# A change to a kernel

A Trainium2 kernel in raw Bass. Each change is traced through the code before it is run; then its result is given, and at the end why.

## The inputs

From the reference program:

~~~python
D_MODEL = 1024
BATCH = 1
SEQ = 512
DEPTH = 1
N_META = 16
EPS = 1e-6
ATT_HEADS = 8
ATT_HEAD_DIM = 64
ATT_WIDTH = ATT_HEADS * ATT_HEAD_DIM
Q_BLOCK = 128
HGRN_HEADS = 8
HGRN_K = 128
HGRN_V = 128
HGRN_KEY_WIDTH = HGRN_HEADS * HGRN_K
HGRN_WIDTH = HGRN_HEADS * HGRN_V
HGRN_CHUNK = 64
N_GROUPS = 4
EXPERTS_PER_GROUP = 8
N_EXPERTS = N_GROUPS * EXPERTS_PER_GROUP
TOP_K = 2
EXPERT_FF = 512
MOE_BLOCK = 128
IN_SIZES = (ATT_WIDTH, ATT_WIDTH, ATT_WIDTH, ATT_HEADS, HGRN_KEY_WIDTH, HGRN_KEY_WIDTH, HGRN_WIDTH, HGRN_WIDTH, D_MODEL, D_MODEL)
IN_WIDTH = sum(IN_SIZES)
D_FF = 2816
FOURIER_GROUPS = 8
FOURIER_GROUP_DIM = 64
D_FOURIER = FOURIER_GROUPS * FOURIER_GROUP_DIM
D_SCONV = 512
SCONV_WIDTH = 3
DN_HEADS = 4
DN_HEAD_DIM = 128
D_DN = DN_HEADS * DN_HEAD_DIM
DN_CONV_WIDTH = 3
CHUNK = 64
N_BRANCH = 3
PROJ_SIZES = (D_FOURIER, 3 * D_SCONV, 3 * D_DN, D_DN, 2 * DN_HEADS, 2 * DN_HEADS, N_BRANCH * D_MODEL)
_drawn_inputs = setup_inputs
def setup_inputs(seed=0):
    out = dict(first_inputs(seed))
    for name, value in second_inputs(seed + 1).items():
        if name != "x":
            out[name + "_2"] = value
    return out
def setup_inputs(seed=0):
    import zlib
    import numpy as np
    out = dict(_drawn_inputs(seed))
    spreads = {}
    factors = {'hgrn_norm_w': 3.416, 'b_router_group': 6.093, 'b_router_expert': 4.662, 'dn_norm_2': 3.91}
    for name, (base, spread) in spreads.items():
        noise = np.random.default_rng([zlib.crc32(name.encode()), seed]).standard_normal(out[name].shape)
        drawn = base * np.exp(spread * noise) if base else spread * noise
        out[name] = jnp.asarray(drawn.astype(out[name].dtype))
    for name, factor in factors.items():
        out[name] = (out[name] * factor).astype(out[name].dtype)
    return out
~~~

## The kernel

This version passes the check below. Parts that the changes do not touch are left out, as marked.

~~~python
from contextlib import ExitStack
import numpy as np
import concourse.bass as bass
from concourse import mybir
F32 = mybir.dt.float32
F32R = mybir.dt.float32r
I32 = mybir.dt.int32
U32 = mybir.dt.uint32
ALU = mybir.AluOpType
ACT = mybir.ActivationFunctionType
AX = mybir.AxisListType.X
MUL, ADD, SUB, MAX = ALU.mult, ALU.add, ALU.subtract, ALU.max
D, NM, S, L = 1024, 16, 512, 528
# ... lines 14 to 34 left out
    at, n = {}, 0
    for name, w in widths.items():
        at[name] = n
# ... lines 38 to 86 left out
    def next(self):
        self.n += 1
        return self.sem
# ... lines 90 to 92 left out
    def at(self, n):
        return self.sem, self.base + n
    def last(self):
        return self.sem, self.base + self.n
class Signals:
    def __init__(self, nc):
        self.nc, self.idle, self.open, self.count = nc, {}, [], 0
    def take(self, engine, name):
        idle = self.idle.setdefault(engine, [])
        if idle:
            sem, base = idle.pop(0)
        else:
            self.count += 1
            sem, base = self.nc.alloc_semaphore(f"{engine}_{name}{self.count}"), 0
        s = Sig(sem, base, engine)
        self.open.append(s)
        return s
    def pe(self, name):
        return self.take("pe", name)
    def dve(self, name):
        return self.take("dve", name)
    def act(self, name):
        return self.take("act", name)
    def pool(self, name):
        return self.take("pool", name)
    def dma(self, name):
        return self.take("dma", name)
    def pdma(self, name):
        return self.take("pdma", name)
# ... lines 122 to 126 left out
class K:
    def __init__(self, nc, a, out):
        self.nc, self.a, self.out = nc, a, out
        self.P, self.V, self.A, self.G, self.SP = nc.tensor, nc.vector, nc.scalar, nc.gpsimd, nc.sync
        self.sig = Signals(nc)
        self.ps = nc.alloc_psum_tensor("ps", [128, 8, 512], F32).ap()
# ... lines 133 to 138 left out
        sb = self.sb
# ... lines 140 to 151 left out
    def sb(self, name, shape, dt=F32):
        return self.nc.alloc_sbuf_tensor(name, shape, dt).ap()
    def both(self, name, shape, st=None):
        at = -(-self.nc.sbuf_base // 32) * 32
        x = st.enter_context(self.nc.sbuf_tensor(name, shape, F32)).ap() if st else self.sb(name, shape)
        return x, self.nc.alloc_sbuf_tensor_at(name + "r", shape, F32R, offset=at).ap()
    def at(self, name, shape, offset, dt=F32):
        return self.nc.alloc_sbuf_tensor_at(name, shape, dt, offset=offset).ap()
# ... lines 160 to 162 left out
        return self.P.matmul(out, lhsT, rhs, start=start, stop=stop, skip_group_check=True)
    def tr(self, out, in_):
        n = in_.shape[0]
        return self.P.transpose(out, in_, self.ident[:n, :n])
# ... lines 167 to 172 left out
    def take(self, *banks):
        for value in dict.fromkeys(v for b in banks for v in self.until[b]):
            self.P.wait_ge(*value)
        for b in banks:
            self.until[b] = ()
    def give(self, banks, *values):
        for b in banks:
            self.until[b] = values
    def busy(self, b, n):
        self.take(b)
        for _ in range(n):
            self.mm(self.ps[:, b, 0:128], self.ones, self.ones, True, True)
    def pair(self, n=3):
        b = 2 * (self.turn % n)
        self.turn += 1
        self.take(b, b + 1)
# ... lines 189 to 295 left out
class Norm:
# ... lines 297 to 313 left out
    def sum_pe(self, m):
        k = self.k
        if m == 0:
            k.take(6, 7)
# ... lines 318 to 330 left out
    def gathered_pe(self, before=0, behind=0):
        k = self.k
        k.take(6, 7)
# ... lines 334 to 351 left out
        k.A.activation(rb, rb, ACT.Exp, scale=-0.5).then_inc(self.root.next(), 1)
# ... lines 353 to 365 left out
class Entry:
# ... lines 367 to 394 left out
    def sum_pe(self):
        k, b = self.k, 6 if self.r0 == 0 else 7
        banks = tuple(range(b, 8))
        k.take(*banks)
# ... lines 399 to 411 left out
        k.A.activation(rb, rb, ACT.Exp, scale=-0.5).then_inc(self.root.next(), 1)
class Split:
    def __init__(self, k, name):
        self.k, self.place, self.size, self.before = k, [], [], {}
# ... lines 416 to 428 left out
    def cast_act(self, i):
        if i < len(self.place):
            self.k.A.wait_ge(*self.k.there(self.place[i]))
            self.k.A.copy(self.halves(i)[0], self.part(i)).then_inc(self.cast.next(), 1)
# ... lines 433 to 442 left out
        self.before[i] = j
# ... lines 444 to 452 left out
class Parts:
    def __init__(self, k, name):
        self.k, self.high, self.low = k, k.sig.act("high" + name), k.sig.dve("low" + name)
    def high_act(self, src, h, *values, scale=1.0):
        after(self.k.A, *values)
        (self.k.A.copy(h, src) if scale == 1.0 else self.k.A.mul(h, src, scale)).then_inc(self.high.next(), 1)
# ... lines 459 to 505 left out
class Attention:
    TODO = [(p, j, q) for p in range(4) for j in range(2) for q in range(4)]
    def __init__(self, k, st, norm, parts, oaT):
        self.ahead = None
        self.k, self.norm, self.parts, self.oaT = k, norm, parts, oaT
        sb = lambda name, shape: st.enter_context(k.nc.sbuf_tensor(name, shape, F32)).ap()
# ... lines 512 to 514 left out
        self.prob, self.probT = sb("P", [128, 3, L]), sb("PT", [128, 3, 5, 128])
# ... lines 516 to 520 left out
        self.exp, self.turn_act, self.o_out = sig.act("exp"), sig.act("turn"), sig.act("o")
        self.gate_dve, self.ones_set, self.k_out = sig.dve("gate"), sig.dve("ones"), sig.dve("k")
        self.top, self.recip, self.prob_out, self.turn_dve = (sig.dve(n) for n in ("top", "recip", "prob", "turn"))
        self.vd, self.vd_out, self.vturn = k.sq[:, 1, :], sig.act("vd"), sig.pe("vturn")
# ... lines 525 to 528 left out
        self.bank = {}
# ... lines 530 to 536 left out
        k, P = self.k, self.k.P
# ... lines 538 to 555 left out
    def project_pe(self, p):
# ... lines 557 to 569 left out
        k.give((b, b + 1), self.vd_out.at(p + 1))
        self.bank["vturn", p] = b = k.pair()
        P = k.P
        P.wait_ge(*self.vd_out.at(p + 1))
        if p == 0:
            P.wait_ge(*k.ld_con.last())
        for m in range(4):
            k.tr(k.ps[:, b, 128 * m:128 * m + 128], self.vd[:, NM + 128 * m:NM + 128 * m + 128])
        k.tr(k.ps[0:NM, b + 1, 0:128], self.vd[:, 0:NM]).then_inc(self.vturn.next(), 1)
        k.give((b, b + 1), self.v_out.at(p + 1))
    def score_pe(self, n):
        k, P = self.k, self.k.P
# ... lines 582 to 594 left out
    def turn_pe(self, n):
        k, P = self.k, self.k.P
# ... lines 597 to 599 left out
        for m in range(q + 1):
            k.tr(k.ps[:, b, 128 * m:128 * m + 128], self.prob[:, u, NM + 128 * m:NM + 128 * m + 128])
        k.tr(k.ps[0:NM, b + 1, 0:128], self.prob[:, u, 0:NM]).then_inc(self.turned.next(), 1)
        k.give((b, b + 1), self.turn_dve.at(n + 1), self.turn_act.at(n + 1))
    def value_pe(self, n):
        k, P = self.k, self.k.P
# ... lines 606 to 608 left out
        P.wait_ge(*self.turn_act.at(n + 1))
        if n % 8 == 0:
            k.take(6)
# ... lines 612 to 618 left out
    def act(self):
        k, A = self.k, self.k.A
# ... lines 621 to 626 left out
        A.activation(f1, f1, ACT.Exp, scale=-1.0).then_inc(g.next(), 1)
        A.wait_ge(*g.last())
        A.activation(f1, f1, ACT.Ln, bias=1.0).then_inc(g.next(), 1)
        self.project_act(0)
        for n in range(len(self.TODO) + 2):
# ... lines 632 to 641 left out
            if 1 <= n <= len(self.TODO):
                m = n - 1
                A.wait_ge(*self.turned.at(m + 1))
                A.copy(self.probT[0:NM, m % 3, 0, :], k.ps[0:NM, self.bank["turn", m] + 1, 0:128]).then_inc(
                    self.turn_act.next(), 1)
            if n >= 2 and (n - 2) % 8 == 7:
                p = (n - 2) // 8
                A.wait_ge(*self.value.at(n - 1))
                A.copy(self.oaT[:, p, :], k.ps[:, 6, :]).then_inc(self.o_out.next(), 1)
    def score_view(self, b, q):
        return self.k.ps[:, b:b + 2, :].rearrange("p a c -> p (a c)")[:, 512 - NM - 128 * q:640]
    def project_act(self, p):
        k, A, i = self.k, self.k.A, p % 2
# ... lines 655 to 664 left out
        A.copy(two(self.vd), k.wide(self.bank["v", p])).then_inc(self.vd_out.next(), 1)
        b = self.bank["vturn", p]
        A.wait_ge(*self.vturn.at(p + 1))
        A.copy(self.va[:, i, 1:5, :].rearrange("p a c -> p (a c)"), k.ps[:, b, :])
        A.copy(self.va[0:NM, i, 0, :], k.ps[0:NM, b + 1, 0:128]).then_inc(self.v_out.next(), 1)
# ... lines 670 to 719 left out
        k, G = self.k, self.k.G
        G.wait_ge(*self.gate_dve.at(5))
        for p in range(4):
            if p >= 2:
                G.wait_ge(*self.value.at(8 * (p - 1)))
            G.dma_start(self.ka[64:65, p % 2], self.fx[2 * p:2 * p + 2, 2, :]).then_inc(self.c_row[p % 2].landing(), 16)
class Branch:
    def __init__(self, k, st, oaT):
        self.k, self.oaT = k, oaT
        self.gt = st.enter_context(k.nc.sbuf_tensor("gt", [128, 2, S], F32)).ap()
        sig = k.sig
        self.prod = sig.pe("bprod")
        self.sigm, self.mixed = sig.act("bsigm"), sig.dve("bmixed")
        self.part, self.chunk, self.bank = {}, {}, {}
    def load(self, W, m):
        k = self.k
        self.W = W
        self.part[m] = W.load(k.a["w_oa"][m, :, 0:1024])
        self.chunk[m] = k.loads
        k.load(k.a["w_oa"][m, :, 1024:1536], 512, self.prod.at(m + 1))
    def pe(self, m, pair):
        k, P = self.k, self.k.P
        wh, wl = self.W.halves_pe(self.part[m])
        self.bank["gate", m] = b = pair()
        for t in range(8):
            for p, (w, x) in enumerate(((wh, k.uh), (wh, k.ul), (wl, k.uh))):
                ins = k.mm(k.ps[:, b, :], w[t], x[:, t, NM:L], t == 0 and p == 0, t == 7 and p == 2)
            if t < 7:
                yield 1
        ins.then_inc(self.W.used.next(), 1)
        k.give((b, b + 1), self.sigm.at(m + 1))
        yield 1
        w = k.chunk(self.chunk[m])
        P.wait_ge(*k.there(self.chunk[m]))
        self.bank["prod", m] = b = pair()
        for t in range(4):
            ins = k.mm(k.ps[:, b, :], w[:, 128 * t:128 * t + 128], self.oaT[:, t, :], t == 0, t == 3)
            if t < 3:
                yield 1
        ins.then_inc(self.prod.next(), 1)
        k.give((b, b + 1), self.mixed.at(m + 1))
    def act(self, m):
        k, A, i = self.k, self.k.A, self.part[m]
        self.W.ahead_act(i)
        for _ in range(7):
            yield 1
        k.table(ACT.Tanh)
        A.wait_ge(*self.W.used.at(i + 1))
        A.activation(self.gt[:, m % 2, :], k.ps[:, self.bank["gate", m], :], ACT.Tanh,
                     scale=0.5).then_inc(self.sigm.next(), 1)
        for _ in range(4):
            yield 1
    def dve(self, m):
        k, V = self.k, self.k.V
        self.W.ahead_dve(self.part[m])
        for _ in range(11):
            yield 1
        V.wait_ge(*self.sigm.at(m + 1))
        V.wait_ge(*self.prod.at(m + 1))
        if m == 0:
            V.wait_ge(*k.spilled.last())
        V.scalar_tensor_tensor(out=k.hT[:, m, NM:L], in0=self.gt[:, m % 2, :], scalar=1.0,
                               in1=k.ps[:, self.bank["prod", m], :], op0=ADD, op1=MUL).then_inc(self.mixed.next(), 1)
class Fill:
    def __init__(self):
        self.rest = []
    def __call__(self, n):
        while n and self.rest:
            if next(self.rest[0], None) is None:
                self.rest.pop(0)
            n -= 1
def load_head(k, W, part, h):
    for n in "fqvg":
        x = "qfvg".index(n)
        part[n, h] = W.load(k.a["w_hg"][h, :, 1024 * x:1024 * x + 1024])
class Hgrn:
    def __init__(self, k, st, oh, branch, W, part, ahead):
        self.k, self.oh, self.branch, self.ahead = k, oh, branch, ahead
        sb = lambda name, shape: st.enter_context(k.nc.sbuf_tensor(name, shape, F32)).ap()
        self.q, self.g = sb("hq", [128, 2, S]), sb("hg", [128, 3, S])
# ... lines 800 to 806 stand in the diff
        sig = k.sig
        self.vd, self.vd_out, self.vturn = k.sq[:, 1, :], sig.act("hvd"), sig.pe("hvturn")
        self.lvl, self.diag = sig.pe("hlevel"), sig.pe("hdiag")
        self.kturn, self.kv, self.o_pe, self.sum = sig.pe("hkturn"), sig.pe("hkv"), sig.pe("ho"), sig.pe("hsum")
        self.lbe, self.q_out, self.f_sig, self.f_log = (sig.act(n) for n in ("hlb", "hq", "hfsig", "hflog"))
        self.v_out, self.g_sig, self.E_out, self.kd_exp = (sig.act(n) for n in ("hv", "hgsig", "hE", "hkdexp"))
        self.d_exp, self.kdt_out, self.o_sq, self.root = (sig.act(n) for n in ("hdexp", "hkdt", "hosq", "hroot"))
        self.lb, self.f_val, self.k_out = (sig.dve(n) for n in ("hlb", "hfval", "hk"))
        self.zero = sig.pool("hzero")
        self.b_out, self.qe_out, self.kd_sub, self.kd_out = (sig.dve(n) for n in ("hb", "hqe", "hkdsub", "hkd"))
        self.d_sub, self.K_out, self.Q_out = sig.dve("hdsub"), sig.dve("hK"), sig.dve("hQ")
        self.sc_out, self.dg_out, self.S_out, self.o_out = (sig.dve(n) for n in ("hsc", "hdg", "hS", "ho"))
        self.gn, self.fin, self.o_log = sig.dve("hgn"), sig.dve("hfin"), sig.act("holog")
        self.sigs = [self.fin, branch.mixed, branch.sigm, self.root]
        self.W, self.part = W, part
        self.bank = {}
        self.np = self.nr = 0
    def pair(self):
        b = 2 * (self.np % 2)
        self.np += 1
        self.k.take(b, b + 1)
        return b
    def row(self):
        b = 4 + self.nr % 2
        self.nr += 1
        self.k.take(b)
        return b
    def sp(self):
        k = self.k
        for h in range(10):
            if 0 < h < 8:
                load_head(k, self.W, self.part, h)
            for m in BESIDE[h]:
                self.branch.load(self.W, m)
    def pool(self):
        G = self.k.G
        G.memset(self.Kl, 0.0).then_inc(self.zero.next(), 1)
        G.memset(self.sc, 0.0).then_inc(self.zero.next(), 1)
    def pe(self):
        fill = Fill()
        for h in range(10):
            fill.rest += ([self.project_pe(h)] if h < 8 else []) + [self.branch.pe(m, self.pair) for m in BESIDE[h]]
            for n in range(8 if h else 0):
                if h < 9:
                    self.level_pe(h - 1, n)
                fill(STEPS[h][0])
                if h >= 2:
                    self.output_pe(h - 2, n)
                fill(STEPS[h][1])
            fill(1000)
    def product_pe(self, n, h, r0, free):
        k, W = self.k, self.W
        wh, wl = W.halves_pe(self.part[n, h])
        self.bank[n, h] = b = self.pair()
        for t in range(8):
# ... lines 862 to 885 stand in the diff
            P.wait_ge(*self.k_out.at(h + 1))
            self.bank["diag", h] = b = self.row()
            for c in range(4):
                ins = k.mm(k.ps[:, b, 128 * c:128 * c + 128], self.kk[:, i, NM + 128 * c:NM + 128 * c + 128],
                           self.q[:, i, 128 * c:128 * c + 128], True, True)
            ins.then_inc(self.diag.next(), 1)
            k.give((b,), self.dg_out.at(h + 1))
            return
        n = beat - 1
        self.bank["level", h, n] = b = self.row()
        P.wait_ge(*self.Q_out.at(7 * h + n + 1))
        for c in range(4):
            ins = k.mm(k.ps[:, b, 64 * c:64 * c + 64], self.Kl[:, n, 128 * c:128 * c + 128],
# ... lines 899 to 911 stand in the diff
            k.take(6, 7)
            P.wait_ge(*self.kdt_out.at(h + 1))
            k.mm(k.ps[:, 7, 0:128], self.kdt[0:NM, i, 0, :], self.vv[0:NM, i3, 0, :], True, True)
            for c in range(3):
                o = 128 * (c + 1)
                ins = k.mm(k.ps[:, 7, o:o + 128], self.kdt[:, i, c + 1, :], self.vv[:, i3, c + 1, :], True, True)
            ins.then_inc(self.kv.next(), 1)
        if 1 <= beat <= 4:
# ... lines 920 to 925 stand in the diff
            k.mm(dst, self.St[:, i, :], self.qe[:, i, 128 * c:128 * c + 128], False, True).then_inc(self.o_pe.next(), 1)
        if beat == 4:
            k.give((7,), self.S_out.at(4 * h + 4))
            k.give((6,), self.o_out.at(h + 1))
        if beat == 6:
            self.bank["sum", h] = b = self.row()
            P.wait_ge(*self.o_sq.at(h + 1))
            k.mm(k.ps[:, b, :], k.ones, k.sq[:, 0, 0:S], True, True).then_inc(self.sum.next(), 1)
            k.give((b,), self.o_log.at(h + 1))
    def act(self):
        A, lbv = self.k.A, self.lbv
        self.k.table(ACT.Exp)
        A.wait_ge(*self.lb.at(3))
        A.activation(lbv[:, 1, :], lbv[:, 1, :], ACT.Exp).then_inc(self.lbe.next(), 1)
        A.activation(lbv[:, 2, :], lbv[:, 2, :], ACT.Exp).then_inc(self.lbe.next(), 1)
        fill = Fill()
        for h in range(10):
            fill.rest += ([self.project_act(h)] if h < 8 else []) + [self.branch.act(m) for m in BESIDE[h]]
            for n in range(8 if h else 0):
                if h == 9 and n in (4, 5):
# ... lines 946 to 964 stand in the diff
    FUNC = {"f": ACT.Sigmoid, "g": ACT.Tanh}
    def project_act(self, h):
        k, A, i, i3 = self.k, self.k.A, h % 2, h % 3
        yield from self.product_act("f", h)
        A.activation(two(self.fs), k.wide(self.bank["f", h]), ACT.Sigmoid).then_inc(self.f_sig.next(), 1)
        yield 1
        self.W.ahead_act(self.part["q", h])
        yield 1
        yield 1
        k.table(ACT.Ln)
        A.wait_ge(*self.f_val.at(h + 1))
        A.activation(self.lf, self.fs, ACT.Ln).then_inc(self.f_log.next(), 1)
        k.table(ACT.Tanh)
        for _ in range(5):
            yield 1
        A.wait_ge(*self.W.used.at(self.part["q", h] + 1))
        A.mul(self.q[:, i, :], k.ps[:, self.bank["q", h], :], 128.0 ** -0.5).then_inc(self.q_out.next(), 1)
        yield 1
        yield from self.product_act("v", h)
        A.copy(two(self.vd), k.wide(self.bank["v", h])).then_inc(self.vd_out.next(), 1)
        yield 1
# ... lines 986 to 996 stand in the diff
            self.k.table(ACT.Exp)
        if n == 0:
            A.wait_ge(*self.b_out.at(h + 1))
            A.activation(self.E[:, i, :], self.bb[:, i, :], ACT.Exp).then_inc(self.E_out.next(), 1)
        if n < 7:
            d = self.dd[:, n % 2, :]
            A.wait_ge(*self.d_sub.at(14 * h + 2 * n + 2))
            A.activation(d, d, ACT.Exp).then_inc(self.d_exp.next(), 1)
        if n == 1:
            A.wait_ge(*self.kd_sub.at(2 * h + 2))
            A.activation(self.kd[:, i, :], self.kd[:, i, :], ACT.Exp).then_inc(self.kd_exp.next(), 1)
# ... lines 1008 to 1015 stand in the diff
            A.wait_ge(*self.o_out.at(h + 1))
            A.activation(k.sq[:, 0, 0:S], self.oo[:, i, :], ACT.Square).then_inc(self.o_sq.next(), 1)
    def root_act(self, h):
        k, A = self.k, self.k.A
        k.table(ACT.Ln)
        A.wait_ge(*self.sum.at(h + 1))
        if h:
            A.wait_ge(*self.fin.at(h))
        rb = k.rb[:, 0:S]
        A.activation(rb, k.ps[:, self.bank["sum", h], :], ACT.Ln, bias=k.eps[:, 0:1], scale=1.0 / 128).then_inc(
            self.o_log.next(), 1)
        A.wait_ge(*self.o_log.last())
        A.activation(rb, rb, ACT.Exp, scale=-0.5).then_inc(self.root.next(), 1)
    def dve(self):
        k, V = self.k, self.k.V
        l0, l1 = k.vec["lb"][:, 0:8], k.vec["lb"][:, 8:16]
        m, x0, x1 = (self.lbv[:, j, :] for j in range(3))
        lb = self.lb
        V.tensor_tensor(m, l0, l1, MAX).then_inc(lb.next(), 1)
        V.wait_ge(*lb.last())
        V.tensor_tensor(x0, l0, m, SUB).then_inc(lb.next(), 1)
        V.tensor_tensor(x1, l1, m, SUB).then_inc(lb.next(), 1)
        V.wait_ge(*self.lbe.at(2))
        V.tensor_tensor(x1, x0, x1, ADD).then_inc(lb.next(), 1)
        V.wait_ge(*lb.last())
        V.reciprocal(x1, x1).then_inc(lb.next(), 1)
        V.wait_ge(*lb.last())
        V.tensor_tensor(x0, x0, x1, MUL).then_inc(lb.next(), 1)
        V.wait_ge(*lb.last())
        V.tensor_scalar(self.omv, x0, -1.0, 1.0, MUL, ADD).then_inc(lb.next(), 1)
        V.tensor_scalar(self.hn, k.vec["hn"], 0.5, None, MUL).then_inc(lb.next(), 1)
        fill = Fill()
        for h in range(10):
            fill.rest += ([self.project_dve(h)] if h < 8 else []) + [self.branch.dve(m) for m in BESIDE[h]]
            for n in range(8 if h else 0):
                if h == 9 and n in (4, 5):
                    self.ahead.rest_dve(n - 4)
                if h < 9:
                    self.level_dve(h - 1, n)
                fill(STEPS[h][0])
                if h >= 2:
                    self.output_dve(h - 2, n)
                fill(STEPS[h][1])
            fill(1000)
    def project_dve(self, h):
        k, V, W, i = self.k, self.k.V, self.W, h % 2
        W.ahead_dve(self.part["f", h])
        for _ in range(7):
            yield 1
        V.wait_ge(*self.f_sig.at(h + 1))
        if h == 0:
            V.wait_ge(*self.lb.at(8))
        V.tensor_scalar(self.fs, self.fs, self.omv[:, h:h + 1], self.lbv[:, 1, h:h + 1], MUL, ADD).then_inc(
            self.f_val.next(), 1)
        V.wait_ge(*self.f_val.last())
        if h >= 2:
            V.wait_ge(*self.K_out.at(7 * (h - 1)))
        V.tensor_scalar(self.kk[:, i, :], self.fs, -1.0, 1.0, MUL, ADD).then_inc(self.k_out.next(), 1)
        yield 1
        W.ahead_dve(self.part["q", h])
        for _ in range(4):
            yield 1
        V.wait_ge(*self.f_log.at(h + 1))
        V.tensor_tensor_scan(self.bb[:, i, :], k.con["rst"], self.lf, 0.0, MUL, ADD).then_inc(self.b_out.next(), 1)
        for _ in range(4):
            yield 1
        for n in "vg":
            W.ahead_dve(self.part[n, h])
            for _ in range(8):
                yield 1
        yield 1
    def level_dve(self, h, n):
        k, V, i = self.k, self.k.V, h % 2
        bb, kd = self.bb[:, i, :], self.kd[:, i, :]
        hs = 64 >> n
        if n < 7:
            nb = S // (2 * hs)
            blocks = lambda x: x.rearrange("p (n x) -> p n x", n=nb)
            B, d3 = blocks(bb[:, NM:L]), blocks(self.dd[:, n % 2, :])
            ref = B[:, :, hs - 1:hs].to_broadcast([128, nb, hs])
# ... lines 1096 to 1099 left out
        if n == 0:
# ... lines 1101 to 1103 left out
            V.tensor_tensor(kd[:, NM:L].rearrange("p (c x) -> p c x", c=4),
                            late[:, :, 127:128].to_broadcast([128, 4, 128]), late, SUB).then_inc(self.kd_sub.next(), 1)
            V.tensor_tensor(kd[:, 0:NM], bb[:, NM - 1:NM].to_broadcast([128, NM]), bb[:, 0:NM], SUB).then_inc(
# ... lines 1107 to 1116 left out
        if n == 2:
            V.wait_ge(*self.kd_exp.at(h + 1))
            V.tensor_tensor(kd, kd, self.kk[:, i, :], MUL).then_inc(self.kd_out.next(), 1)
# ... lines 1120 to 1131 left out
        V.wait_ge(*(self.sc_out if n else self.dg_out).last())
# ... lines 1133 to 1137 left out
        ins.then_inc(self.sc_out.next(), 1)
    def output_dve(self, h, n):
        k, V, i, i3 = self.k, self.k.V, h % 2, h % 3
# ... lines 1141 to 1152 left out
        if n == 7:
            rb = k.rb[:, 0:S]
            V.wait_ge(*self.root.at(h + 1))
            V.scalar_tensor_tensor(out=rb, in0=self.g[:, i3, :], scalar=1.0, in1=rb, op0=ADD, op1=MUL).then_inc(
# ... lines 1157 to 1163 left out
        sb = lambda n: st.enter_context(k.nc.sbuf_tensor(n, [128, 8, S], F32R)).ap()
# ... lines 1165 to 1171 left out
        self.bank = {}
# ... lines 1173 to 1175 left out
        self.bank[i] = b = k.pair()
# ... lines 1177 to 1209 left out
        k, A, W = self.k, self.k.A, self.W
# ... lines 1211 to 1320 left out
class Route:
    def __init__(self, k, st, mix, nxt):
        self.k, self.mix, self.norm, self.nxt = k, mix, mix.nrm, nxt
        sb = lambda name, shape, dt=F32: st.enter_context(k.nc.sbuf_tensor(name, shape, dt)).ap()
# ... lines 1325 to 1353 left out
        self.bank = {}
    def pe(self):
        k, P = self.k, self.k.P
# ... lines 1357 to 1395 left out
    def row_pe(self, i):
        k = self.k
        self.bank["row", i] = b = k.pair()
        for x in range(8):
            ins = k.tr(k.ps[:, b + x // 4, 128 * (x % 4):128 * (x % 4) + 128],
# ... lines 1401 to 1404 left out
        A, ps, b = self.k.A, self.k.ps, self.bank["row", i]
# ... lines 1406 to 1409 left out
    def act(self):
        k, A = self.k, self.k.A
        self.norm.root_act()
        A.wait_ge(*self.tturn.at(1))
        A.copy(self.rt, k.ps[:, self.bank["lturn"] + 1, 0:4]).then_inc(self.rooted.next(), 1)
# ... lines 1415 to 1587 left out
class Experts:
# ... lines 1589 to 1591 left out
        sb = lambda name, shape, dt=F32: st.enter_context(k.nc.sbuf_tensor(name, shape, dt)).ap()
# ... lines 1593 to 1657 left out
    def to_pe(self, n):
        k, b, (q, m) = self.k, self.bank("to", n), divmod(n, 8)
        k.take(b)
# ... lines 1661 to 1667 left out
    def rows_pe(self, e):
        k, b = self.k, self.bank("x", e)
        k.take(b)
# ... lines 1671 to 1676 left out
    def product_pe(self, what, e, x, chunk, n, ready, used, *free):
        k, b = self.k, self.bank(what, e)
        k.take(b)
# ... lines 1680 to 1690 left out
    def turn_pe(self, e):
        k, b = self.k, self.bank("h", e)
        k.take(b)
# ... lines 1694 to 1699 left out
    def act(self):
        k, A = self.k, self.k.A
        self.rows_act(0)
        for e in range(NE + 1):
# ... lines 1704 to 1716 left out
            if e:
# ... lines 1718 to 1721 left out
                A.copy(self.yb[q % 2][p:p + 64, 0:512], k.ps[0:64, self.bank("out", e - 1), :]).then_inc(
                    self.y_act.next(), 1)
                if e > NE - 2:
                    A.wait_ge(*self.y_act.at(e))
                    A.copy(self.yh[q % 2][p:p + 64, 0:512], self.yb[q % 2][p:p + 64, 0:512]).then_inc(self.high.next(), 1)
                elif p:
                    A.wait_ge(*self.y_dve.at(e))
                    A.wait_ge(*self.y_act.at(e))
                    A.copy(self.yh[q % 2], self.yb[q % 2]).then_inc(self.high.next(), 1)
        self.ahead.cast_act(1)
        self.ahead.cast_act(2)
    def rows_act(self, e):
        k, A = self.k, self.k.A
# ... lines 1735 to 1737 left out
        A.copy(self.xT[:, e % 2].rearrange("p a c -> p (a c)"), k.ps[:, self.bank("x", e), :]).then_inc(
# ... lines 1739 to 1812 left out
class Overflow:
    def __init__(self, k, st, route):
        self.k, self.route, self.idx, self.ov = k, route, route.more, route.ov
        sb = lambda name, shape, dt=F32: st.enter_context(k.nc.sbuf_tensor(name, shape, dt)).ap()
# ... lines 1817 to 1862 left out
    def pe(self):
        k, P = self.k, self.k.P
        P.wait_ge(*self.got.at(16))
        for x in range(8):
            ins = k.tr(k.ps[:, 0, 64 * x:64 * x + 64], self.xg[:, 128 * x:128 * x + 128])
# ... lines 1868 to 1877 left out
        for x in range(4):
            ins = k.tr(k.ps[:, 3, 64 * x:64 * x + 64], self.hb[:, 1, 128 * x:128 * x + 128])
# ... lines 1880 to 1893 left out
        k, A = self.k, self.k.A
# ... lines 1895 to 1919 left out
class BlockEnd:
# ... lines 1921 to 1947 left out
    def meta_pe(self):
        k = self.k
        k.take(7)
# ... lines 1951 to 1956 left out
        k, A, rb = self.k, self.k.A, self.k.rb[:, 0:NM]
# ... lines 1958 to 1961 left out
        A.activation(rb, rb, ACT.Exp, scale=-0.5).then_inc(self.mroot.next(), 1)
    def act(self, added, W):
        k, A = self.k, self.k.A
        A.wait_ge(*self.small.at(6))
        A.copy(k.uh[:, :, 0:NM], self.um).then_inc(self.mhigh.next(), 1)
# ... lines 1967 to 2028 left out
    def sum_pe(self):
        k = self.k
        k.take(6)
# ... lines 2032 to 2040 left out
        k.A.activation(rb, rb, ACT.Exp, scale=-0.5).then_inc(self.root.next(), 1)
# ... lines 2042 to 2048 left out
        self.bank = b = k.pair(4)
# ... lines 2050 to 2058 left out
        k.A.activation(r, r, ACT.Exp, scale=-0.5).then_inc(self.rroot.next(), 1)
# ... lines 2060 to 2099 left out
class Ffn:
# ... lines 2101 to 2104 left out
        sb = lambda n, shape, dt=F32: st.enter_context(k.nc.sbuf_tensor(n + name, shape, dt)).ap()
# ... lines 2106 to 2118 left out
        self.bank = {}
# ... lines 2120 to 2142 left out
    def give(self, b, value):
        self.k.give((b, b + 1) if self.r0 == 0 else (b,), value)
# ... lines 2145 to 2161 left out
    def fourth_pe(self):
# ... lines 2163 to 2172 left out
        self.bank[3] = b = 6
        k.turn += 1
        for j in (1, 0):
            k.take(b + j)
# ... lines 2177 to 2182 left out
    def pe(self):
# ... lines 2184 to 2187 left out
        for g in range(3):
            nt = self.NT[g]
            for j in range(nt):
                for x in range(2):
# ... lines 2192 to 2195 left out
                    if r0 and i < 7:
                        b = 2 * i - 7
                        k.take(b)
# ... lines 2199 to 2313 left out
class Tail:
# ... lines 2315 to 2327 left out
        self.bank = {}
# ... lines 2329 to 2340 left out
    def product_pe(self, x, m):
# ... lines 2342 to 2345 left out
        k.take(b)
# ... lines 2347 to 2352 left out
    def pe(self):
# ... lines 2354 to 2360 left out
        k.take(6)
# ... lines 2362 to 2365 left out
        k.take(7)
# ... lines 2367 to 2380 left out
        k.A.activation(rb, rb, ACT.Exp, scale=-0.5).then_inc(self.root.next(), 1)
# ... lines 2382 to 2475 left out
class Decays:
    def __init__(self, k, st):
        self.k = k
        sb = lambda name, shape: st.enter_context(k.nc.sbuf_tensor(name, shape, F32)).ap()
# ... lines 2480 to 2489 left out
        self.bank = {}
    def pe1(self, W, i, xh, xl):
        k, P = self.k, self.k.P
# ... lines 2493 to 2496 left out
    def logits_pe(self):
        k, P = self.k, self.k.P
        self.bank["logit"] = b = 6
        k.take(6)
        P.wait_ge(*self.row_out.at(1))
        for n in range(NC2):
            ins = k.tr(k.ps[0:C2, b, 16 * n:16 * n + 16], self.bl[:, C2 * n:C2 * n + C2])
# ... lines 2504 to 2508 left out
        k, A, y = self.k, self.k.A, self.tmp[:, 1]
# ... lines 2510 to 2516 left out
        A.activation(y, y, ACT.Exp, scale=-1.0).then_inc(self.soft.next(), 1)
        A.wait_ge(*self.soft.last())
        A.activation(y, y, ACT.Ln, bias=1.0).then_inc(self.soft.next(), 1)
# ... lines 2520 to 2537 left out
    def pe2(self):
        k, P = self.k, self.k.P
        P.wait_ge(*self.g_out.at(1))
        self.bank["cums"] = b = 7
        k.take(7)
# ... lines 2543 to 2559 left out
        A = self.k.A
# ... lines 2561 to 2564 left out
class ConvFourier:
    def __init__(self, k, st, norm, gains, sc, fo, dec):
        self.k, self.norm, self.gains, self.sc, self.fo, self.dec = k, norm, gains, sc, fo, dec
        sb = lambda name, shape: st.enter_context(k.nc.sbuf_tensor(name, shape, F32)).ap()
# ... lines 2569 to 2579 left out
        self.sc_out, self.cs_out = sig.dve("csc"), sig.dve("ccs")
# ... lines 2581 to 2583 left out
        self.sigs = [self.sc_out, self.fo_out, self.parts.low, *dec.sigs]
        self.bank = {}
# ... lines 2586 to 2608 left out
        k, P, W, dec = self.k, self.k.P, self.W, self.dec
# ... lines 2610 to 2653 left out
    def act(self):
        k, A = self.k, self.k.A
        W = self.W
        for j in range(4):
# ... lines 2658 to 2662 left out
            A.copy(two(self.uf[:, i, 0:L]), k.wide(self.bank[j, 3])).then_inc(self.f_out.next(), 1)
            W.ahead_act(part[0])
            A.wait_ge(*W.used.at(part[0] + 1))
            if j >= 2:
                A.wait_ge(*self.sc_out.at(j - 1))
            A.copy(two(self.bt[:, i]), k.wide(self.bank[j, 0])).then_inc(self.b_out.next(), 1)
            W.ahead_act(part[1])
            A.wait_ge(*W.used.at(part[1] + 1))
            A.copy(two(self.ct[:, i]), k.wide(self.bank[j, 1])).then_inc(self.c_out.next(), 1)
# ... lines 2672 to 2684 left out
        for j in range(4):
# ... lines 2686 to 2688 left out
            A.copy(self.cq[:, j % 2, :], k.ps[:, self.bank["big", j] + 1, 0:LF]).then_inc(self.q_out.next(), 1)
    def dve(self):
# ... lines 2691 to 2695 left out
        for j in range(4):
# ... lines 2697 to 2731 left out
            V.tensor_tensor(self.sc[:, j, :], self.sc[:, j, :], rb, MUL).then_inc(self.sc_out.next(), 1)
# ... lines 2733 to 2764 left out
class Gates:
# ... lines 2766 to 2772 left out
        self.part, self.chunk, self.bank = {}, {}, {}
# ... lines 2774 to 2784 left out
        self.bank[what, m] = b = pair()
# ... lines 2786 to 2795 left out
        self.bank[what, m] = b = pair()
# ... lines 2797 to 2810 left out
        yield from self.out_pe("S", m, tiles(kt(w[:, 512:1024], 4), 4), self.sc, NM, pair, self.s_mul.at(m + 1))
        yield from self.gate_pe("d", m, pair, self.sigm.at(3 * m + 3))
    def act(self, m):
        k, A, W, gt = self.k, self.k.A, self.W, self.gt
        for j, what in enumerate("fs"):
            for _ in range(4):
                yield 1
            W.ahead_act(self.part[what, m])
            for _ in range(3):
# ... lines 2820 to 2826 left out
        for _ in range(8 + 4):
            yield 1
        W.ahead_act(self.part["d", m])
        for _ in range(3):
# ... lines 2831 to 2835 left out
    def dve(self, m):
        k, V, W, gt = self.k, self.k.V, self.W, self.gt
        mg = k.hT[:, m, NM:L]
        for what in "fs":
            for _ in range(5):
                yield 1
            W.ahead_dve(self.part[what, m])
            for _ in range(3):
                yield 1
        for _ in range(3):
# ... lines 2846 to 2851 left out
        for _ in range(4):
            yield 1
        V.wait_ge(*self.prod.at(2 * m + 2))
        V.scalar_tensor_tensor(out=gt[:, 1, :], in0=gt[:, 1, :], scalar=1.0, in1=k.ps[:, self.bank["S", m], :], op0=ADD,
                               op1=MUL).then_inc(self.s_mul.next(), 1)
# ... lines 2857 to 2859 left out
        for _ in range(5):
            yield 1
        W.ahead_dve(self.part["d", m])
        for _ in range(3):
            yield 1
    def pool(self, m):
        k, G = self.k, self.k.G
        for _ in range(31):
# ... lines 2868 to 2873 left out
class DeltaNet:
    def __init__(self, k, st, dn, dec, gates):
        self.k, self.dn, self.dec, self.gates = k, dn, dec, gates
        sb = lambda name, shape: st.enter_context(k.nc.sbuf_tensor(name, shape, F32)).ap()
# ... lines 2878 to 2913 left out
        self.weights, self.bank = {}, {}
# ... lines 2915 to 2927 left out
    def one(self):
        b = self.nb % 4
        self.nb += 1
        self.k.take(b)
        return b
    def pair(self):
# ... lines 2934 to 2936 left out
        self.k.take(b, b + 1)
        return b
    def beside(self):
        b = 4 + 2 * (self.ns % 2)
        self.ns += 1
        self.k.take(b, b + 1)
# ... lines 2943 to 2952 left out
    def at(self, x, d, n):
        return x[:, d, C2 * n:C2 * n + C2]
# ... lines 2955 to 2963 left out
        k, P = self.k, self.k.P
# ... lines 2965 to 2987 left out
        self.bank[n, h] = b = self.beside()
# ... lines 2989 to 3016 left out
    def prepare_pe(self, h, fill):
        k, P = self.k, self.k.P
        for y, n in enumerate("vk"):
            x = self.source(n, h)
            P.wait_ge(*(self.unit.at(2 * h + 1) if y else self.silu.at(3 * h + 3)))
            for g in range(2):
                self.bank["turn", h, y, g] = b = self.one()
                for c in range(3):
                    c0 = C2 * (3 * g + c)
                    ins = k.tr(k.ps[0:C2, b, 128 * c:128 * c + 128], x[:, c0:c0 + C2])
# ... lines 3027 to 3039 left out
    def decay_pe(self, h, fill):
        k, P, dec = self.k, self.k.P, self.dec
# ... lines 3042 to 3057 left out
        for d in range(2):
# ... lines 3059 to 3061 left out
            for n in range(NC2):
                ins = k.tr(self.part(b, n, C2), self.at(self.TT, d, n))
            ins.then_inc(self.turn0.next(), 1)
            k.give((b, b + 1), self.t_at(h, 0, d))
    def invert_pe(self, h, m, fill):
        k, P = self.k, self.k.P
# ... lines 3068 to 3085 left out
        for d in range(2 if m < 6 else 0):
# ... lines 3087 to 3090 left out
            for n in range(NC2):
                ins = k.tr(self.part(b, n, C2), self.at(self.TT, d, n))
# ... lines 3093 to 3095 left out
        k, P = self.k, self.k.P
# ... lines 3097 to 3111 left out
        k, P = self.k, self.k.P
# ... lines 3113 to 3144 left out
        k, P = self.k, self.k.P
# ... lines 3146 to 3151 left out
        k, A = self.k, self.k.A
# ... lines 3153 to 3170 left out
    def z_act(self, h):
        k, A, i = self.k, self.k.A, self.weights["z", h]
        for _ in range(4):
            yield 1
        self.W.ahead_act(i)
        for _ in range(3):
# ... lines 3177 to 3183 left out
    def row_act(self, n, h, x):
        k, A = self.k, self.k.A
        A.wait_ge(*self.W.used.at(self.weights[n, h] + 1))
        A.copy(two(self.xb[:, x, 1:L + 1]), k.wide(self.bank[n, h])).then_inc(self.x_out.next(), 1)
# ... lines 3188 to 3196 left out
        k, A = self.k, self.k.A
# ... lines 3198 to 3203 left out
        A.activation(k.rb, k.rb, ACT.Exp, scale=-0.5).then_inc(self.root.next(), 1)
    def project_act(self, h):
        k, A, W = self.k, self.k.A, self.W
        late = 4 if h else 0
        for _ in range(late):
            yield 1
        W.ahead_act(self.weights["k", h])
        for _ in range(7 - late):
# ... lines 3212 to 3216 left out
        for _ in range(4):
# ... lines 3218 to 3222 left out
        for _ in range(2):
# ... lines 3224 to 3227 left out
        for _ in range(2):
            yield 1
        self.root_act(h, 0)
        for _ in range(2):
# ... lines 3232 to 3235 left out
        for _ in range(3):
# ... lines 3237 to 3244 left out
    def prepare_act(self, h, fill):
        k, A = self.k, self.k.A
        for y, dst in enumerate((self.vt, self.kt)):
            A.wait_ge(*self.turn.at(4 * h + 2 * y + 2))
            A.copy(dst[:, 3:6, :].rearrange("p a c -> p (a c)"),
# ... lines 3250 to 3252 left out
        A.copy(two(self.KK[:, 0, :]), self.row(self.bank["kk", h, 0])).then_inc(self.kk_out.next(), 1)
        fill(4)
    def decay_act(self, h, fill):
        k, A = self.k, self.k.A
# ... lines 3257 to 3266 left out
        for d in range(2):
            fill(5)
            A.wait_ge(*self.turn0.at(2 * h + d + 1))
            A.copy(two(self.T[:, d, :]), self.row(self.bank["t", h, 0, d])).then_inc(self.t_out.next(), 1)
    def invert_act(self, h, m, fill):
        k, A = self.k, self.k.A
        for d in range(2):
# ... lines 3274 to 3277 left out
            A.copy(two(self.P1[:, d, :]), self.row(self.bank["mm1", h, m, d])).then_inc(self.p1_out.next(), 1)
        fill(3)
        for d in range(2 if m < 6 else 0):
# ... lines 3281 to 3283 left out
            A.copy(two(self.T[:, d, :]), self.row(self.bank["t", h, m, d])).then_inc(self.t_out.next(), 1)
    def solve_act(self, h, d):
        k, A = self.k, self.k.A
        for g in range(2):
            A.wait_ge(*self.u_pe.at(4 * h + 2 * d + g + 1))
            A.copy(self.u[:, d, 3 * g:3 * g + 3, :].rearrange("p a c -> p (a c)"),
                   k.ps[0:C2, self.bank["u", h, d, g], 0:384]).then_inc(self.u_out.next(), 1)
        A.wait_ge(*self.w_pe.at(2 * h + d + 1))
        A.copy(two(self.wT[:, d, :]), k.wide(self.bank["w", h, d])).then_inc(self.w_out.next(), 1)
    def step_act(self, h, step, d, fill):
        k, A = self.k, self.k.A
# ... lines 3295 to 3298 left out
        if step < 3:
            A.wait_ge(*self.o_pe.at(12 * h + 2 * step + d + 1))
            A.copy(self.of[:, C2 * n:C2 * n + C2], k.ps[:, self.bank["o", h, step, d], 0:C2]).then_inc(
                self.of_out.next(), 1)
    def finish_act(self, h, fill):
        k, A = self.k, self.k.A
# ... lines 3305 to 3313 left out
        A.activation(rb, rb, ACT.Exp, scale=-0.5).then_inc(self.oroot.next(), 1)
# ... lines 3315 to 3335 left out
    def z_dve(self, h):
        for _ in range(5):
            yield 1
        self.W.ahead_dve(self.weights["z", h])
        for _ in range(3):
# ... lines 3341 to 3352 left out
    def project_dve(self, h):
        W = self.W
        late = 5 if h else 0
        for _ in range(late):
            yield 1
        W.ahead_dve(self.weights["k", h])
        for _ in range(8 - late):
            yield 1
        self.conv_dve("k", h, 0, *([self.kk.at(2 * h)] if h else []))
        for _ in range(5):
            yield 1
        W.ahead_dve(self.weights["q", h])
        for _ in range(3):
# ... lines 3366 to 3368 left out
        for _ in range(4):
# ... lines 3370 to 3373 left out
        for _ in range(3):
# ... lines 3375 to 3449 left out
        S = self.Sd[:, d, :]
# ... lines 3451 to 3471 left out
    def pool(self):
        for h in range(4):
            for d in range(2):
                self.decay_pool(h, d)
            for m in (2 * h, 2 * h + 1):
                for _ in self.gates.pool(m):
# ... lines 3478 to 3493 left out
class MixerEnd:
# ... lines 3495 to 3505 left out
        self.bank = {}
# ... lines 3507 to 3523 left out
    def pe(self):
        k, P, heads = self.k, self.k.P, self.net.dn_out
# ... lines 3526 to 3529 left out
        for m in range(8):
# ... lines 3531 to 3533 left out
            k.take(b)
# ... lines 3535 to 3550 left out
    def act(self):
        k, A, W, y = self.k, self.k.A, self.W, self.gb
# ... lines 3553 to 3556 left out
        for m in range(8):
            W.ahead_act(m)
            if m % 2:
                A.wait_ge(*W.used.at(m + 1))
                A.copy(y[:, m, NM:L], k.ps[:, self.bank["o", m], :]).then_inc(self.y_act.next(), 1)
# ... lines 3562 to 3621 left out
        sb = lambda name, n: st.enter_context(k.nc.sbuf_tensor(name, [128, 4, n], F32)).ap()
# ... lines 3623 to 3664 left out
    A = np.asarray
# ... lines 3666 to 3689 left out
    at = lambda j, t: w[:, :, s[j] + 128 * t:s[j] + 128 * t + 128]
# ... lines 3691 to 3717 left out
    at = lambda j, m: w[:, :, s2[j] + 128 * m:s2[j] + 128 * m + 128]
# ... lines 3719 to 3759 left out
~~~

## The check

Each version is built for the chip and then run in the instruction-level simulator with its race detector on. The run must end, and the outputs must be finite and agree with the reference within bounds. A version can fail by a data race, a semaphore race, a deadlock, NaN or inf, wrong values, a read of memory that it has not written, or a refusal by the build. The simulator fills memory that was never written with NaN and refuses most reads of bytes that still belong to an earlier tile.

## Change 1, to the kernel above

~~~diff
--- before.py
+++ after.py
@@ -800,7 +800,7 @@
         self.fs, self.kk, self.lf = sb("hfs", [128, L]), sb("hk", [128, 2, L]), sb("hlf", [128, L])
         self.bb, self.vv = sb("hb", [128, 2, L]), sb("hv", [128, 3, 5, 128])
         self.E, self.qe, self.kd = sb("hE", [128, 2, L]), sb("hqe", [128, 2, S]), sb("hkd", [128, 2, L])
-        self.kdt, self.dd = sb("hkdt", [128, 2, 5, 128]), sb("hdd", [128, 2, S])
+        self.kdt, self.dd = sb("hkdt", [128, 2, 4, 128]), sb("hdd", [128, 2, S])
         self.Kl, self.Ql, self.sc = sb("hKl", [128, 7, S]), sb("hQl", [128, 7, 256]), sb("hsc", [128, 2, S])
         self.St, self.oo = sb("hS", [128, 2, 128]), sb("ho", [128, 2, S])
         self.lbv, self.omv, self.hn = sb("lbv", [128, 3, 8]), sb("omv", [128, 8]), sb("hnh", [128, 1])
@@ -862,24 +862,28 @@
             for p, (w, x) in enumerate(((wh, k.uh), (wh, k.ul), (wl, k.uh))):
                 for j, (c0, c1) in enumerate(split(r0, L)):
                     ins = k.mm(k.ps[:, b + j, 0:c1 - c0], w[t], x[:, t, c0:c1], t == 0 and p == 0, t == 7 and p == 2)
+            if n == "g" and t == 4:
+                self.vturn_pe(h)
             if t < 7:
                 yield 1
         ins.then_inc(W.used.next(), 1)
         k.give((b, b + 1), free.at(h + 1))
         yield 1
     def project_pe(self, h):
-        k, P = self.k, self.k.P
         yield from self.product_pe("f", h, 0, self.f_sig)
         yield from self.product_pe("q", h, NM, self.q_out)
         yield from self.product_pe("v", h, 0, self.vd_out)
         yield from self.product_pe("g", h, NM, self.g_sig)
+        yield 1
+    def vturn_pe(self, h):
+        k = self.k
         self.bank["vturn", h] = b = self.pair()
-        P.wait_ge(*self.vd_out.at(h + 1))
+        self.np += 1
+        k.P.wait_ge(*self.vd_out.at(h + 1))
         for m in range(4):
             k.tr(k.ps[:, b, 128 * m:128 * m + 128], self.vd[:, NM + 128 * m:NM + 128 * m + 128])
         k.tr(k.ps[0:NM, b + 1, 0:128], self.vd[:, 0:NM]).then_inc(self.vturn.next(), 1)
         k.give((b, b + 1), self.v_out.at(h + 1))
-        yield 1
     def level_pe(self, h, beat):
         k, P, i = self.k, self.k.P, h % 2
         if beat == 0:
@@ -899,13 +903,13 @@
                        self.Ql[:, n, 64 * c:64 * c + 64], True, True)
         ins.then_inc(self.lvl.next(), 1)
         k.give((b,), self.sc_out.at(7 * h + n + 1))
-        if beat == 7:
-            k.take(4, 5)
+        if beat == 5:
+            k.take(7)
             P.wait_ge(*self.kd_out.at(h + 1))
-            for c in range(4):
-                k.tr(k.ps[:, 4, 128 * c:128 * c + 128], self.kd[:, i, NM + 128 * c:NM + 128 * c + 128])
-            k.tr(k.ps[0:NM, 5, 0:128], self.kd[:, i, 0:NM]).then_inc(self.kturn.next(), 1)
-            k.give((4, 5), self.kdt_out.at(h + 1))
+            for c in range(3):
+                k.tr(k.ps[:, 7, 128 * c:128 * c + 128], self.kd[:, i, NM + 128 * c:NM + 128 * c + 128])
+            k.tr(k.ps[0:NM, 7, 384:512], self.kd[:, i, 0:NM]).then_inc(self.kturn.next(), 1)
+            k.give((7,), self.kdt_out.at(h + 1))
     def output_pe(self, h, beat):
         k, P, i, i3 = self.k, self.k.P, h % 2, h % 3
         if beat == 0:
@@ -920,6 +924,7 @@
             c = beat - 1
             if c == 0:
                 P.wait_ge(*self.qe_out.at(h + 1))
+                P.wait_ge(*self.sc_out.at(7 * (h + 1)))
             dst = k.ps[:, 6, 128 * c:128 * c + 128]
             k.mm(dst, self.vv[:, i3, c + 1, :], self.sc[:, i, 128 * c:128 * c + 128], True, False)
             P.wait_ge(*self.S_out.at(4 * h + c + 1))
@@ -946,19 +951,21 @@
                     self.ahead.cast_act(n - 4)
                 if h < 9:
                     self.level_act(h - 1, n)
+                if h < 9 and n == 6:
+                    self.turn_act(h - 1)
                 if h >= 2:
                     self.output_act(h - 2, n)
                 fill(STEPS[h][0])
                 if h >= 2 and n == 6:
                     self.root_act(h - 2)
-                if h < 9 and n == 7:
-                    self.turn_act(h - 1)
                 fill(STEPS[h][1])
             fill(1000)
     def product_act(self, n, h):
         self.W.ahead_act(self.part[n, h])
-        for _ in range(7):
+        for t in range(7):
             yield 1
+            if n == "g" and t == 4:
+                self.vturn_act(h)
         if n in self.FUNC:
             self.k.table(self.FUNC[n])
         self.k.A.wait_ge(*self.W.used.at(self.part[n, h] + 1))
@@ -986,11 +993,12 @@
         yield from self.product_act("g", h)
         A.activation(self.g[:, i3, :], k.ps[:, self.bank["g", h], :], ACT.Tanh, scale=0.5).then_inc(self.g_sig.next(), 1)
         yield 1
-        b = self.bank["vturn", h]
+        yield 1
+    def vturn_act(self, h):
+        k, A, i3, b = self.k, self.k.A, h % 3, self.bank["vturn", h]
         A.wait_ge(*self.vturn.at(h + 1))
         A.copy(self.vv[:, i3, 1:5, :].rearrange("p a c -> p (a c)"), k.ps[:, b, :])
         A.copy(self.vv[0:NM, i3, 0, :], k.ps[0:NM, b + 1, 0:128]).then_inc(self.v_out.next(), 1)
-        yield 1
     def level_act(self, h, n):
         A, i = self.k.A, h % 2
         if n < 7:
@@ -1008,8 +1016,8 @@
     def turn_act(self, h):
         k, A, i = self.k, self.k.A, h % 2
         A.wait_ge(*self.kturn.at(h + 1))
-        A.copy(self.kdt[:, i, 1:5, :].rearrange("p a c -> p (a c)"), k.ps[:, 4, :])
-        A.copy(self.kdt[0:NM, i, 0, :], k.ps[0:NM, 5, 0:128]).then_inc(self.kdt_out.next(), 1)
+        A.copy(self.kdt[:, i, 1:4, :].rearrange("p a c -> p (a c)"), k.ps[:, 7, 0:384])
+        A.copy(self.kdt[0:NM, i, 0, :], k.ps[0:NM, 7, 384:512]).then_inc(self.kdt_out.next(), 1)
     def output_act(self, h, n):
         k, A, i = self.k, self.k.A, h % 2
         if n == 5:
~~~

### Trace

**Step 1. The hunks.**
1. `kdt` goes from `[128, 2, 5, 128]` to `[128, 2, 4, 128]` in SBUF.
2. `product_pe` calls `vturn_pe(h)` inside the "g" product at t == 4. `project_pe` loses the block and keeps its last yield. `vturn_pe` adds `self.np += 1`. Touched: banks 0-3, `vd_out`, `vturn`, `v_out`.
3. `level_pe`: the kd transposes move from beat 7, banks 4 and 5, to beat 5, bank 7. There are three full chunks instead of four, and the meta turn goes to columns 384:512.
4. `output_pe`: adds `P.wait_ge(*self.sc_out.at(7 * (h + 1)))` at c == 0.
5. ACT `turn_act(h - 1)` moves from n == 7 to n == 6, before `output_act`.
6. `product_act` calls `vturn_act(h)` after the fifth yield of "g"; the old copies leave `project_act`.
7. `turn_act` reads bank 7, 0:384 and 384:512.

**Step 2. Shapes of kdt.** Who reads index 4? `output_pe` beat 0 reads `self.kdt[0:NM, i, 0, :]` and `self.kdt[:, i, c + 1, :]` for c = 0..2, so indices 0..3. The writer fills `kdt[:, i, 1:4, :]`, 3·128 = 384 columns, from `k.ps[:, 7, 0:384]`, and index 0 from 384:512. Transposes write 0:128, 128:256, 256:384, and `[0:NM, 384:512]` from a [128, 16] input. That is 2048 bytes, exactly one bank. Every byte read is written. The buffer shrinks by 1024 bytes per partition, a multiple of 32, so the rounding in `both` is undisturbed. Offsets passed to `at` elsewhere are left out.

**Step 3. Bank 7 ownership.** In loop h the PE runs `level_pe(h-1, n)`, a fill, `output_pe(h-2, n)`, a fill.
- Loop 1, beat 5: `k.take(7)` waits on whatever the earlier phase gave. Then `give((7,), kdt_out.at(1))`.
- Loop 2, beat 0: `output_pe(0, 0)` does `k.take(6, 7)`, waiting for kdt_out 1, then writes kv. Beat 4 gives bank 7 with `S_out.at(4)`. Beat 5: `level_pe(1, 5)` takes 7, waits S_out 4, transposes, gives kdt_out.at(2).
- Loop 8: head 7 is turned at beat 5, kdt_out.at(8). Loop 9 turns nothing; `output_pe(7, 0)` waits for 8.

Could the DVE still be reading kv at beat 5? The last kv column block belongs to the fourth state update, and beat 4 already waits `S_out.at(4 * h + 4)`. The DVE lines that read it are left out, but the same count guarded the bank before. Bank 6 accumulates across two matmuls, yet nothing accumulates in bank 7, so `first_mm` clearing there harms no sum (PSUM page of the Trainium skill).

**Step 4. kd and kdt hazards.** kd must be complete at beat 5. `P.wait_ge(*self.kd_out.at(h + 1))` remains, and `kd_out` is incremented at DVE n == 2 after `kd_exp` from ACT n == 1, so no later beat is needed. kdt[i] is overwritten for head h at ACT n == 6. Its last reader was the kv of head h-2, one loop earlier at beat 0. `A.wait_ge(*self.kturn.at(h + 1))` covers it, since the tensor-engine page says matmuls complete in program order.

**Step 5. What the removed `k.take(4, 5)` carried.** It waited for the last sc_out of the head before kturn, so kdt_out used to imply a finished `sc`. Now kturn at beat 5 has only seen Q_out for levels 0..4. Does `output_pe` read `sc` early? The added wait has 7 sc_out counts per head: `give((b,), self.sc_out.at(7 * h + n + 1))` with n = 0..6 ends at 7h + 7. Head 0 waits 7, head 3 waits 28, head 7 waits 56. That is the final count each time, so the read is ordered.

Did ACT lean on the old kturn for reusing `q[:, i]`? Level 5 and 6 products on the DVE read q of head h-2 in loop h-1. ACT writes q of head h after `A.wait_ge(*self.f_val.at(h + 1))`, which the DVE posts in loop h after all of them. The W.used wait likewise follows PE beat 7, which waited Q_out 7(h-2)+7. `g[:, i3]` of head h-3 is read by the DVE in loop h-1 and is covered by the same f_val.

**Step 6. Row banks 4 and 5.** `row()` still takes and gives every use. The sum at beat 6 gives its bank to o_log; beat 7 uses the other, and the next diag takes the sum's bank and waits o_log, posted by `root_act` at n == 6. The bank left at sc_out.at(56) at the end has a reached value, as that wait occurs in loop 9.

**Step 7. Banks 0-3.** Head 0: f takes np 0 → bank 0, q np 1 → 2, v np 2 → 0, g np 3 → 2, vturn np 4 → 0, then np becomes 6, so the next pair is bank 0. Does vturn hit g's bank? No: g is in 2, vturn in 0 and 1. `pair()` waits vd_out, which v gave. The next gate takes bank 0, whose holder is v_out; the following one takes 2, given by g_sig after t == 7. Fill runs only `rest[0]` until it ends, so no branch takes a pair mid-product. Each head uses six and each branch two, so parity repeats for heads 3 and 7. The local `b` and `ins` in `product_pe` are not overwritten.

**Step 8. Beat positions and deadlock.** PE: three products give 24 yields, t == 4 of g is in step 28. ACT: f 7+1, two, then five, q 1 = 16 yields; v 7+1 = 24; the fifth g yield is 29, so `vturn_act` runs in step 29. The vd copy is in step 23. PE step 28 needs ACT step 23 and ACT step 29 needs PE step 28; each looks backwards. The g cast needed by the PE lies no later than `ahead_act` in step 24. Totals are unchanged: PE 33, ACT still two yields after the activation. Does root_act between fills cross this? It waits a sum that the PE issues at the same point between fills.

ACT `turn_act` at n == 6 needs PE beat 5 before its fill, which needs kd_out (DVE n == 2) and S_out already waited. No cycle appears.

**Step 9. vd and vv.** vd of head h+1 is written after ACT waited `vturn.at(h + 1)` for head h. `vv[:, h % 3]` is overwritten after vturn of h, and PE reads of head h-3 ended in loop h-1. Readers of vv come after kdt_out of the same head, posted one loop after the v copies on the same queue, whose instructions are strict FIFO. vd is `k.sq[:, 1]`, while Square writes `k.sq[:, 0]`, so they do not overlap.

**Step 10. Weighing.** No fault was met. The riskiest access is the `sc` read in `output_pe` no longer covered by banks 4 and 5; the line `P.wait_ge(*self.sc_out.at(7 * (h + 1)))` closes it. Second is bank 7 shared by kv and kturn, closed by the S_out and kdt_out gives. The remaining doubt lies in left-out DVE lines and address-based aliases. The forecast is a pass.

Verdict before the run: it passes the check (chance of passing: 90 in 100).

### Result

The version passed the check. It also gave the right result on a Trainium2 chip.

## Why change 1 passed

A near version failed with a data race:

~~~text
RaceCondition: Single-core race (core 0)
READ(hsc) without proper synchronization with prior op WRITE(hsc) which is DVE instruction #807, but this READ is only synchronized with DVE instructions through #806.
Prior Instruction I-5612 : DVE CopyPredicated wait:S[dve_hsc51]>=55 out=[dt.float32@hsc_set+513:[[1024, 128], [2, 64]]] in=[dt.int32@con_set+1280:[[1940, 128], [1, 64]], dt.float32@ps_set+2048:[[4096, 128], [1, 64]]] 
[cut]
~~~

From that version to this one:

~~~diff
--- before.py
+++ after.py
@@ -925,4 +925,5 @@
             if c == 0:
                 P.wait_ge(*self.qe_out.at(h + 1))
+                P.wait_ge(*self.sc_out.at(7 * (h + 1)))
             dst = k.ps[:, 6, 128 * c:128 * c + 128]
             k.mm(dst, self.vv[:, i3, c + 1, :], self.sc[:, i, 128 * c:128 * c + 128], True, False)
~~~

The riskiest spot is the read of `sc` in `output_pe`. Before the change, `k.take(4, 5)` at beat 7 made `kturn` wait for the head's last `sc_out`, so `kdt_out` implied that `sc` was complete. Beat 5 with `k.take(7)` drops that.

For heads 0 to 6 the row banks still order the read. The next loop's diagonal and level-0 calls to `row()` take both banks before c == 0, and one of those banks was given `sc_out.at(7 * h + 7)`. Loop 9 has no `level_pe`, so nothing does this for head 7. There only `P.wait_ge(*self.sc_out.at(7 * (h + 1)))`, 56 for that head, orders the read.

The near version lacks exactly this line. Its unordered write is a CopyPredicated waiting `S[dve_hsc51]>=55` (7·7 + 6), with output offset 513 (half i = 1), step 2, and input at `ps_set+2048`, which is bank 4. That fits head 7's last level. The READ is likely the `self.sc` matmul in loop 9, since the message does not name the reader. The message supplies the rule: a read must be synchronized with DVE instructions at least through the write, here #807, while this one reached only #806.

The trace in hindsight. The forecast was right. Step 5 decided it: it saw what the removed `k.take(4, 5)` carried and closed it with counts 7, 28 and 56, which recount correctly. It did not note that, by the printed row calls, only head 7 in loop 9 lacked other cover; the message fits that head. Step 3's view of the DVE reads of bank 7 rested on left-out lines, and Step 7's "next gate" rested on the unseen `BESIDE`. The simulator pass closes those orderings for the checker. The chip run shows a right result, though it does not by itself prove every ordering.

To carry over. When a bank take is moved or dropped in a software-pipelined loop, list what its wait implied for other buffers. Then test the last loop, where the later takes that covered earlier trips no longer run.
